# Two-layer block with gated linear recurrence, Conformer convolution and mixture of experts

A Trainium2 kernel in raw Bass, and a series of changes to it. Each change is traced through the code, then its result is given.

The sync engine streams weight units into a six-slot ring `raw`. The Scalar and Vector engines split each unit into high and low float32r parts, and the PE multiplies them as three products per tile. After the dense layers the Vector engine ranks the tokens by expert. Eight expert passes then gather tokens, run the gated feed-forward in seven chunks of 512 columns, and combine the result of the preceding pass into `h`; further passes run for experts with more than 128 tokens. The engines run separate queues over shared SBUF views, the PE, Scalar and Vector engines also over eight PSUM banks, and counting semaphores such as `unit_done`, `mul_done`, `al_done`, `act_turned` and `comb_added` order every access across engines.

## The inputs

The reference program's inputs, by name, type and shape:

~~~text
x: float32 [1, 256, 1024]
ev_norm_mix: float32 [1, 1024]
ev_w_in: float32 [1, 1024, 3584]
ev_conv_w: float32 [1, 3, 512]
hgrn_lower_bounds: float32 [3, 512]
ev_gnorm: float32 [1, 128]
ev_w_out: float32 [1, 1024, 1024]
ev_norm_ffn: float32 [1, 1024]
ev_ffn_w1: float32 [1, 1024, 2816]
ev_ffn_w3: float32 [1, 1024, 2816]
ev_ffn_w2: float32 [1, 2816, 1024]
od_norm_mix: float32 [1, 1024]
od_w_pw1: float32 [1, 1024, 2048]
od_b_pw1: float32 [1, 2048]
od_w_dw: float32 [1, 31, 1024]
od_b_dw: float32 [1, 1024]
od_ln_g: float32 [1, 1024]
od_ln_b: float32 [1, 1024]
od_w_pw2: float32 [1, 1024, 1024]
od_b_pw2: float32 [1, 1024]
od_norm_ffn: float32 [1, 1024]
od_router: float32 [1, 1024, 8]
od_moe_w1: float32 [1, 8, 1024, 3584]
od_moe_w3: float32 [1, 8, 1024, 3584]
od_moe_w2: float32 [1, 8, 3584, 1024]
final_norm: float32 [1024]
~~~

## The kernel

This version passes the check below. Parts that the changes do not touch are left out, as marked.

~~~python
from contextlib import ExitStack
import numpy as np
import concourse.bass as bass
from concourse import mybir
P = 128
F32 = mybir.dt.float32
F32R = mybir.dt.float32r
U8 = mybir.dt.uint8
U32 = mybir.dt.uint32
I32 = mybir.dt.int32
ALU = mybir.AluOpType
ACT = mybir.ActivationFunctionType
AX = mybir.AxisListType
EPS = 1e-6
T = 256
TT = T // P
D = 1024
KD = D // P
CONV = 512
HEADS = 4
TAPS = 3
CHUNK = 64
CONF_K = 31
FF = 2816
FE = 3584
E = 8
SLOTS = P
PAD = CONF_K - 1
UNIT = 2048
RAW = 6
SPLIT = 3
AHEAD = 2
N_IN, N_OUT, N_UP, N_DOWN, N_PW1, N_PW2 = 14, 4, 22, 11, 8, 4
U_OUT = N_IN
U_UP = U_OUT + N_OUT
U_DOWN = U_UP + N_UP
U_PW1 = U_DOWN + N_DOWN
U_PW2 = U_PW1 + N_PW1
DENSE = U_PW2 + N_PW2
CHUNKS = FE // 512
PER_PASS = 4 * CHUNKS + FE // 256
PAIRS = FF // 256
assert PER_PASS % RAW == 0 and U_UP % RAW == 0 and RAW % SPLIT == 0 and PER_PASS % SPLIT == 0
TURNS = PER_PASS // RAW
AX0, AB0, AC0, Q0, F0, I0, G0 = (512 * i for i in range(7))
IN_COLS = [F0, F0 + 256, Q0, Q0 + 256, I0, I0 + 256, G0, G0 + 256,
           AX0, AC0, AB0, AX0 + 256, AC0 + 256, AB0 + 256]
V_BDW, V_LNG, V_LNB, V_BA, V_BB, V_LOW, V_CW, V_DW = 0, 1, 2, 3, 4, 5, 8, 11
NV = V_DW + CONF_K
LEVELS = 8
CROSS = LEVELS
RC = 2 * E + 1
def constants():
    s, t = np.arange(P)[:, None], np.arange(P)[None, :]
    flat = [np.eye(P), s < t, np.ones((P, P)), np.broadcast_to(t, (P, P))]
    masks = [s == t]
    for b in (1 << np.arange(LEVELS - 1)):
        masks.append((s // (2 * b) == t // (2 * b)) & (s // b % 2 == 0) & (t // b % 2 == 1))
    return (np.concatenate([np.asarray(m, np.float32) for m in flat], 1),
            np.concatenate([np.asarray(m, np.float32) for m in masks], 1))
def build_program(nc, x, ev_norm_mix, ev_w_in, ev_conv_w, hgrn_lower_bounds, ev_gnorm, ev_w_out,
                  ev_norm_ffn, ev_ffn_w1, ev_ffn_w3, ev_ffn_w2, od_norm_mix, od_w_pw1, od_b_pw1,
                  od_w_dw, od_b_dw, od_ln_g, od_ln_b, od_w_pw2, od_b_pw2, od_norm_ffn, od_router,
                  od_moe_w1, od_moe_w3, od_moe_w2, final_norm, const_f32, const_masks, out):
    with ExitStack() as ctx:
        def sb(name, shape, dt=F32):
            return ctx.enter_context(nc.sbuf_tensor(name, shape, dt))
        def sem(name):
            return ctx.enter_context(nc.semaphore(name))
# ... lines 70 to 79 left out
        xs = sb("xs", [P, TT, D])
        work = sb("work", [P, 6144])
        row = sb("row", [P, D])
        cst = sb("cst", [P, 4 * P])
        masks = sb("masks", [P, LEVELS, P], U8)
        vecT = sb("vecT", [P, KD, NV])
        router = sb("router", [P, KD, E])
# ... lines 87 to 107 left out
        oh = sb("oh", [P, 2, TT, E])
        msk = sb("msk", [P, TT, E])
        rank = sb("rank", [P, TT, RC])
        gate = sb("gate", [P, TT, RC])
        counts = sb("counts", [P, E], I32)
        gate_slot = sb("gate_slot", [P, 1])
        ident, upper, ones, iota = (cst[:, P * i:P * (i + 1)] for i in range(4))
        gnorm_row = sb("gnorm_row", [P, P])
        dec = [xs[:, 0, :], xs[:, 1, :]]
        vec_rows = work[0:NV, 0:D]
        mask_rows = work[:, 2048:3072]
        k_t = work[:, 0:1024]
        bsum = work[:, 1024:2048]
        v_t = work[:, 2048:3072].rearrange("p (t c) -> p t c", t=TT)
        sc = work[:, 3072:4608].rearrange("p (b h t) -> p b h t", b=3, h=HEADS)
        keep = work[:, 3072:4096]
        ax = work[:, 4608:5120]
        upad = work[:, 5120:5636].rearrange("p (c t) -> p c t", c=2)
        gq = row[:, :].rearrange("p (t c) -> p t c", t=TT)
        yb = work[:, 0:1024].rearrange("p (t c) -> p t c", t=TT)
        osq = work[:, 1024:2048]
        up_s = [work[:, 512 * i:512 * (i + 1)] for i in range(3)]
        up_p = [work[:, 1536 + 512 * i:2048 + 512 * i] for i in range(3)]
        glu = work[:, 0:KD * (T + PAD)].rearrange("p (c t) -> p c t", c=KD)
        dwc = work[:, 2304:4352].rearrange("p (c t) -> p c t", c=KD)
        sg = [work[:, 4352:4864], work[:, 4864:5376]]
        zz = [work[:, 0:512], work[:, 512:1024]]
        xTf = work[:, 0:2048].rearrange("p (c t) -> p c t", c=KD)
        moe_s = [work[:, 0:512], work[:, 512:1024]]
        moe_p = [work[:, 1024:1536], work[:, 1536:2048]]
        selg = work[:, 2048:2304].rearrange("p (t s) -> p t s", t=TT)
        xg_hi, xg_lo = xT_hi[:, 0:D], xT_lo[:, 0:D]
        y_hi, y_lo = xT_hi[:, D:2 * D], xT_lo[:, D:2 * D]
        xs_hi = act_hi[:, FE:FE + 2 * D].rearrange("p (t c) -> p t c", t=TT)
        xs_lo = act_lo[:, FE:FE + 2 * D].rearrange("p (t c) -> p t c", t=TT)
        ps = ctx.enter_context(nc.psum_tensor("ps", [P, 8, 512], F32))
        landed = [sem(f"landed{i}") for i in range(RAW)]
        x_in = sem("x_in")
        cst_in = sem("cst_in")
        vec_in = sem("vec_in")
        row_in = sem("row_in")
# ... lines 149 to 156 left out
        xs_ready = sem("xs_ready")
        turned = sem("turned")
        xh_done = sem("xh_done")
        xl_done = sem("xl_done")
        vec_turned = sem("vec_turned")
        low_dif = sem("low_dif")
        masks_ready = sem("masks_ready")
        low_exp = sem("low_exp")
        dve_own = sem("dve_own")
        sig_done = sem("sig_done")
        fg_ready = sem("fg_ready")
        ln_done = sem("ln_done")
        k_ready = sem("k_ready")
        q_copied = sem("q_copied")
# ... lines 171 to 216 left out
        routed = sem("routed")
        sel_ready = sem("sel_ready")
        gathered = sem("gathered")
        gath_hi = sem("gath_hi")
        gath_lo = sem("gath_lo")
        moe_ready = sem("moe_ready")
        silu_done = sem("silu_done")
        mul_done = sem("mul_done")
        act_turned = sem("act_turned")
        ah_done = sem("ah_done")
        al_done = sem("al_done")
        selg_turned = sem("selg_turned")
        selT_done = sem("selT_done")
        yh_done = sem("yh_done")
        yl_done = sem("yl_done")
        comb_done = sem("comb_done")
        comb_added = sem("comb_added")
        fin_ready = sem("fin_ready")
        w_in, w_out = ev_w_in[0], ev_w_out[0]
        w1, w3, w2 = ev_ffn_w1[0], ev_ffn_w3[0], ev_ffn_w2[0]
        pw1, pw2 = od_w_pw1[0], od_w_pw2[0]
        def hi_unit(k):
            return w_hi[:, k % SPLIT, :]
        def lo_unit(k):
            return w_lo[:, k % SPLIT, :]
        def split_hi(act, k, turn=0):
            act.wait_ge(landed[k % RAW], 16 * turn + 16 * (k // RAW + 1))
            if k >= SPLIT:
                act.wait_ge(unit_done, RAW * turn + k - SPLIT + 1)
            act.activation(hi_unit(k), raw[:, k % RAW, :], ACT.Copy).then_inc(hi_done, 1)
        def split_lo(dve, k, turn=0):
            dve.wait_ge(hi_done, RAW * turn + k + 1)
            dve.tensor_tensor(lo_unit(k), raw[:, k % RAW, :], hi_unit(k).bitcast(F32),
                              ALU.subtract).then_inc(lo_done, 1)
        def load(sp, k, src, turn=0):
            if k >= RAW:
                sp.wait_ge(lo_done, RAW * turn + k - RAW + 1)
            sp.dma_start(raw[:, k % RAW, :].rearrange("p (r n) -> p r n", r=src.shape[1]),
                         src).then_inc(landed[k % RAW], 16)
        def cols(w, n0, n):
            return w[:, bass.ds(n0, n)].rearrange("(k p) n -> p k n", p=P)
        def rows(w, k0, k):
            return w[k0 * P:(k0 + k) * P, :].rearrange("(k p) n -> p k n", p=P)
        block = ctx.enter_context(nc.Block())
        @block.sync
        def _(sp):
            for t in range(TT):
                sp.dma_start(h[:, t, :], x[0, t * P:(t + 1) * P, :]).then_inc(x_in, 16)
            for k in range(N_IN):
                load(sp, k, cols(w_in, IN_COLS[k], 256))
            for j in range(N_OUT):
                load(sp, U_OUT + j, rows(w_out, 2 * j, 2))
            with sp.Fori(0, PAIRS // 3) as i:
                for m in range(3):
                    load(sp, U_UP + 2 * m, cols(w1, i * 768 + 256 * m, 256), i)
                    load(sp, U_UP + 2 * m + 1, cols(w3, i * 768 + 256 * m, 256), i)
            for j in range(PAIRS // 3 * 3, PAIRS):
                load(sp, U_UP + 2 * j, cols(w1, 256 * j, 256))
                load(sp, U_UP + 2 * j + 1, cols(w3, 256 * j, 256))
            for j in range(N_DOWN):
                load(sp, U_DOWN + j, rows(w2, 2 * j, 2))
            for j in range(N_PW1 // 2):
                load(sp, U_PW1 + 2 * j, cols(pw1, 256 * j, 256))
                load(sp, U_PW1 + 2 * j + 1, cols(pw1, D + 256 * j, 256))
            for j in range(N_PW2):
                load(sp, U_PW2 + j, rows(pw2, 2 * j, 2))
            def one(w, e):
                return w[0, bass.ds(e, 1)].rearrange("a k n -> (a k) n")
            def expert_loads(e, p):
                e1, e3, e2 = one(od_moe_w1, e), one(od_moe_w3, e), one(od_moe_w2, e)
                for k in range(PER_PASS):
                    if k < 4 * CHUNKS:
                        src = (e1 if k % 4 < 2 else e3)[k % 2 * 512:k % 2 * 512 + 512, k // 4 * 512:(k // 4 + 1) * 512]
                        src = src.rearrange("(k p) n -> p k n", p=P)
                    else:
                        src = rows(e2, 2 * (k - 4 * CHUNKS), 2)
                    load(sp, DENSE + k, src, TURNS * p)
            with sp.Fori(0, E) as e:
                expert_loads(e, e)
            sp.wait_ge(routed, 1)
            passes = sp.alloc_register("sp_passes")
            sp.reg_mov(passes, E)
            with sp.Fori(0, E) as e:
                n = sp.value_load(counts[0:1, bass.ds(e, 1)])
                with sp.If(n > SLOTS):
                    expert_loads(e, sp.snap(passes))
                    sp.reg_add(passes, passes, 1)
                with sp.Else():
                    sp.nop()
                sp.nop()
            for t in range(TT):
                sp.wait_ge(fin_ready, t + 1)
                sp.dma_start(out[0, t * P:(t + 1) * P, :], xs[:, t, :]).then_inc(out_done, 16)
            sp.wait_ge(out_done, 16 * TT)
        @block.gpsimd
        def _(pool):
            def load_row(vec):
                pool.dma_start(row[:, :], vec.to_broadcast([P, D])).then_inc(row_in, 16)
            def inverse_root(n, into, src, scale, cnt, m, m_ready, r_ready):
                pool.tensor_scalar(m, src, scale, EPS, ALU.mult, ALU.add).then_inc(m_ready, 1)
                pool.wait_ge(m_ready, n)
                pool.tensor_tensor(into, m, mhalf[:, 0:cnt], ALU.pow).then_inc(r_ready, 1)
            def norm(n):
                pool.wait_ge(sq_done, 2 * (n + 1))
                if n:
                    pool.wait_ge(xs_ready, 2 * n)
                inverse_root(n + 1, rstd[:, :], ss[:, :], 1.0 / D, TT, ms[:, :], ms_ready, rstd_ready)
            load_row(ev_norm_mix[0:1, :])
            pool.memset(mhalf[:, :], -0.5).then_inc(zeroed, 1)
            pool.wait_ge(zeroed, 1)
            norm(0)
            pool.wait_ge(o_sum, TT)
            pool.tensor_scalar(osq[:, 0:8], oss[:, :], 1.0 / P, EPS, ALU.mult, ALU.add).then_inc(o_ms, 1)
            pool.wait_ge(o_ms, 1)
            pool.tensor_tensor(orstd[:, :], osq[:, 0:8], mhalf[:, :], ALU.pow).then_inc(o_rstd, 1)
            pool.wait_ge(yb_ready, 2)
            load_row(ev_norm_ffn[0:1, :])
            norm(1)
            pool.wait_ge(xs_ready, 4)
            load_row(od_norm_mix[0:1, :])
            norm(2)
            pool.wait_ge(xs_ready, 6)
            load_row(od_b_pw2[0:1, :])
            pool.wait_ge(bias_added, 2)
            load_row(od_norm_ffn[0:1, :])
            pool.wait_ge(ln_var, 1)
            pool.tensor_scalar(ms[:, :], lnmv[:, :, 1], 1.0, EPS, ALU.mult, ALU.add).then_inc(ln_ms, 1)
            pool.wait_ge(ln_ms, 1)
            pool.tensor_tensor(rstd[:, :], ms[:, :], mhalf[:, 0:TT], ALU.pow).then_inc(ln_rstd, 1)
            pool.wait_ge(ln_ready, 2)
            norm(3)
            pool.wait_ge(xs_ready, 8)
            load_row(final_norm.unsqueeze(0))
            norm(4)
        @block.scalar
        def _(act):
            act.dma_start(cst[:, :], const_f32).then_inc(cst_in, 16)
            for r, v in ((V_BDW, od_b_dw), (V_LNG, od_ln_g), (V_LNB, od_ln_b)):
                act.dma_start(vec_rows[r:r + 1, :], v[0:1, :]).then_inc(vec_in, 16)
            act.dma_start(vec_rows[V_BA:V_BA + 2, :], od_b_pw1.rearrange("a (r c) -> (a r) c", r=2)).then_inc(vec_in, 16)
            act.dma_start(vec_rows[V_DW:V_DW + CONF_K, :], od_w_dw[0]).then_inc(vec_in, 16)
            for a in range(2):
                act.dma_start(vec_rows[V_LOW:V_LOW + 3, a * CONV:(a + 1) * CONV], hgrn_lower_bounds).then_inc(vec_in, 16)
                act.dma_start(vec_rows[V_CW:V_CW + TAPS, a * CONV:(a + 1) * CONV], ev_conv_w[0]).then_inc(vec_in, 16)
            act.dma_start(mask_rows, const_masks).then_inc(cst_in, 16)
            act.dma_start(router[:, :, :], od_router[0].rearrange("(k p) e -> p k e", p=P)).then_inc(cst_in, 16)
            act.dma_start(gnorm_row[:, :], ev_gnorm[0:1, :].to_broadcast([P, P])).then_inc(cst_in, 16)
            def squares(n):
                for t in range(TT):
                    if n == 0:
                        act.wait_ge(x_in, 16 * TT)
                    act.activation(xs[:, t, :], h[:, t, :], ACT.Square,
                                   accum_out=ss[:, t:t + 1]).then_inc(sq_done, 1)
            def turned_hi(n, b0):
                for j in range(4):
                    act.wait_ge(turned, 4 * n + j + 1)
                    act.activation(xT_hi[:, 512 * j:512 * (j + 1)], ps[:, b0 + j, :], ACT.Copy).then_inc(xh_done, 1)
            def tick(k):
                if k + AHEAD < DENSE:
                    split_hi(act, k + AHEAD)
# ... lines 377 to 382 left out
            for k in range(N_IN):
# ... lines 384 to 386 left out
                    act.activation(dec[0][:, 512 * k:512 * (k + 1)], ps[:, k, :], ACT.Sigmoid).then_inc(sig_done, 1)
                if k == 2:
                    act.wait_ge(fg_ready, 1)
                    act.activation(dec[1], dec[0], ACT.Ln).then_inc(ln_done, 1)
                if k == 3:
                    act.wait_ge(k_ready, 1)
                    act.wait_ge(ln_done, 1)
                    act.wait_ge(unit_done, 4)
                    act.activation(dec[0].rearrange("p (b n) -> p b n", b=2), ps[:, 2:4, :],
                                   ACT.Copy).then_inc(q_copied, 1)
                if k == 4:
                    act.wait_ge(masks_ready, 1)
                if k in (4, 5, 6, 7):
                    act.wait_ge(unit_done, k + 1)
                    into = (v_t if k < 6 else gq)[:, :, 256 * (k % 2):256 * (k % 2 + 1)]
                    act.activation(into, ps[:, k % 2, :].rearrange("p (t c) -> p t c", t=TT),
                                   ACT.Copy).then_inc(in_copied, 1)
                if k in (8, 11):
                    act.wait_ge(unit_done, k + 1)
                    if k == 11:
                        act.wait_ge(ya_lo, 1)
                    act.activation(ax, ps[:, 0 if k == 8 else 1, :], ACT.Copy).then_inc(in_copied, 1)
                if 4 <= k <= 11:
                    level = k - 3
# ... lines 411 to 416 left out
                if k == 12:
                    act.wait_ge(in_copied, 4)
                    act.activation(row[:, :], row[:, :], ACT.Silu).then_inc(g_silu, 1)
                    act.wait_ge(scored, 2 * LEVELS + 1)
                    act.activation(sc[:, 1, :, :], ps[:, 4, :].rearrange("p (h t) -> p h t", h=HEADS),
                                   ACT.Copy).then_inc(cross_copied, 1)
# ... lines 423 to 486 left out
            def gather_hi(n, r):
                act.wait_ge(gathered, 2 * n + r - 1)
                act.activation(xg_hi[:, 512 * r:512 * (r + 1)], ps[:, 5, :], ACT.Copy).then_inc(gath_hi, 1)
            def y_round(p):
                act.wait_ge(unit_done, PER_PASS * p + DENSE)
                act.wait_ge(selT_done, p + 1)
                act.wait_ge(comb_added, 2 * p + 1)
                act.activation(y_hi.rearrange("p (b n) -> p b n", b=2), ps[:, 6:8, :], ACT.Copy,
                               scale=gate_slot[:, 0:1]).then_inc(yh_done, 1)
            def expert_pass(p, own_gather, g_off):
                for k in range(AHEAD):
                    split_hi(act, DENSE + k, TURNS * p)
                y_round(p)
                if own_gather:
                    for r in range(2):
                        gather_hi(p + g_off, r)
                for k in range(PER_PASS):
                    if k + AHEAD < PER_PASS:
                        split_hi(act, DENSE + k + AHEAD, TURNS * p)
                    c = k // 4
                    if k < 4 * CHUNKS and k % 4 == 1:
                        act.wait_ge(unit_done, PER_PASS * p + DENSE + k + 1)
                        act.wait_ge(mul_done, CHUNKS * p + (c if c >= 2 else 1))
                        act.activation(moe_s[c % 2], ps[:, 2 * (c % 2), :], ACT.Silu).then_inc(silu_done, 1)
                    if k % 4 == 1 and 1 <= c <= CHUNKS:
                        act.wait_ge(act_turned, CHUNKS * p + c + 1)
                        act.activation(act_hi[:, 512 * (c - 1):512 * c], ps[:, 4, :], ACT.Copy).then_inc(ah_done, 1)
                    if not own_gather and k in (31, 35):
                        gather_hi(p + g_off + 1, (k - 31) // 4)
            for r in range(2):
                gather_hi(1, r)
            act.wait_ge(moe_ready, 1)
# ... lines 519 to 523 left out
            with act.Fori(0, E) as e:
                n = act.value_load(counts[0:1, bass.ds(e, 1)])
                with act.If(n > SLOTS):
                    expert_pass(act.snap(passes), True, 2)
                    act.reg_add(passes, passes, 1)
                with act.Else():
                    act.nop()
                act.nop()
            p = act.snap(passes)
            y_round(p)
            act.wait_ge(comb_added, 2 * p + 3)
            squares(4)
        @block.vector
        def _(dve):
            own = [0]
            def link(ins):
                own[0] += 1
                ins.then_inc(dve_own, 1)
                dve.wait_ge(dve_own, own[0])
            def tick(k):
                if k + AHEAD < DENSE:
                    split_lo(dve, k + AHEAD)
            def norm_rows(n):
                dve.wait_ge(rstd_ready, n + 1)
                dve.wait_ge(row_in, 16 * (n + 1 + (n >= 3)))
                for t in range(TT):
                    dve.scalar_tensor_tensor(xs[:, t, :], h[:, t, :], rstd[:, t:t + 1], row[:, :],
                                             ALU.mult, ALU.mult).then_inc(xs_ready if n < 4 else fin_ready, 1)
            def turned_lo(n, b0):
                for j in range(4):
                    dve.wait_ge(xh_done, 4 * n + j + 1)
                    dve.tensor_tensor(xT_lo[:, 512 * j:512 * (j + 1)], ps[:, b0 + j, :],
                                      xT_hi[:, 512 * j:512 * (j + 1)].bitcast(F32), ALU.subtract).then_inc(xl_done, 1)
            def residual(n, banks):
                for t in range(TT):
                    for half in range(2):
                        part = h[:, t, 512 * half:512 * (half + 1)]
                        ins = dve.tensor_tensor(part, part, ps[:, banks + 2 * t + half, :], ALU.add)
                        ins.then_inc(res_added, 1)
            for k in range(AHEAD):
                split_lo(dve, k)
            norm_rows(0)
            dve.wait_ge(cst_in, 64)
            dve.tensor_copy(masks[:, :, :], mask_rows.rearrange("p (l t) -> p l t", l=LEVELS)).then_inc(masks_ready, 1)
            dve.wait_ge(vec_turned, 1)
            link(dve.tensor_copy(vecT[:, :, :], ps[:, 0, 0:KD * NV].rearrange("p (k v) -> p k v", k=KD)))
            low = [vecT[:, 0:4, V_LOW + i] for i in range(3)]
            link(dve.tensor_tensor(lowm[:, :], low[0], low[1], ALU.max))
            link(dve.tensor_tensor(lowm[:, :], lowm[:, :], low[2], ALU.max))
            for i in range(3):
# ... lines 574 to 585 left out
            def exponents(level):
# ... lines 587 to 589 left out
                if level < CROSS:
# ... lines 591 to 595 left out
                    if b < CHUNK:
                        ins = dve.tensor_tensor(e4[:, :, 1, :], s4[:, :, 1, :], end, ALU.subtract)
                    else:
                        ins = dve.tensor_copy(e4[:, :, 1, :], s4[:, :, 1, :])
                    ins.then_inc(e_ready, 1)
                else:
                    e4 = to.rearrange("p (h c t) -> p h c t", h=HEADS, c=4)
                    s4 = bsum.rearrange("p (h c t) -> p h c t", h=HEADS, c=4)
# ... lines 604 to 607 left out
            def decay(level):
                dve.wait_ge(exp_done, level)
                n, b = (512 // (1 << (level - 1)), 1 << (level - 1)) if level < CROSS else (HEADS, P)
                e4 = dec[level % 2].rearrange("p (n a b) -> p n a b", n=n, a=2)
                k4 = k_t.rearrange("p (n a b) -> p n a b", n=n, a=2)
# ... lines 613 to 615 left out
            def pick(level):
                for t in range(TT):
                    dve.wait_ge(scored, 2 * level + t + 1)
                    dve.copy_predicated(sc[:, 2 * t, :, :], masks[:, level, :].unsqueeze(1).to_broadcast([P, HEADS, P]),
                                        ps[:, 4 + t, :].rearrange("p (h t) -> p h t", h=HEADS)).then_inc(masked, 1)
            def conv_half(half):
# ... lines 622 to 628 left out
                for tap in range(TAPS):
                    for c in range(2):
                        wt = vecT[:, 2 * half + c, V_CW + tap:V_CW + tap + 1]
                        if tap == 0:
                            ins = dve.tensor_scalar(a2[:, c, :], upad[:, c, 0:T], wt, None, ALU.mult)
                        else:
                            ins = dve.scalar_tensor_tensor(a2[:, c, :], upad[:, c, tap:tap + T], wt, a2[:, c, :],
                                                           ALU.mult, ALU.add)
# ... lines 637 to 639 left out
            def gate_half(half):
                dve.wait_ge(unit_done, 11 + 3 * half)
                dve.tensor_tensor(ax, ax, ps[:, half, :], ALU.mult).then_inc(ab_read, 1)
                dve.wait_ge(ya_hi, half + 1)
                dve.tensor_tensor(act_lo[:, 512 * half:512 * (half + 1)], ax,
                                  act_hi[:, 512 * half:512 * (half + 1)].bitcast(F32), ALU.subtract).then_inc(ya_lo, 1)
            for k in range(N_IN):
# ... lines 647 to 655 left out
                if k == 2:
                    dve.wait_ge(ln_done, 1)
                    link(dve.tensor_tensor_scan(bsum, keep, dec[1], 0.0, ALU.mult, ALU.add))
                    exponents(1)
# ... lines 660 to 675 left out
                if k == 12:
                    dve.wait_ge(cst_in, 64)
                    dve.wait_ge(g_silu, 1)
                    link(dve.tensor_tensor(row[:, :].rearrange("p (g c) -> p g c", c=P),
# ... lines 680 to 732 left out
            def conv_taps(n):
                for c, tap in todo[:n]:
# ... lines 735 to 737 left out
                    if tap == 0:
                        ins = dve.tensor_scalar(dwc[:, c, :], glu[:, c, 0:T], wt, vecT[:, c, V_BDW:V_BDW + 1],
                                                ALU.mult, ALU.add)
                    else:
                        ins = dve.scalar_tensor_tensor(dwc[:, c, :], glu[:, c, tap:tap + T], wt, dwc[:, c, :],
                                                       ALU.mult, ALU.add)
# ... lines 744 to 800 left out
            link(ins)
            dve.tensor_tensor(msk[:, :, :], oh[:, 0, :, :], oh[:, 1, :, :], ALU.add).then_inc(mask_ready, 1)
            dve.wait_ge(ge_done, 1)
            link(dve.tensor_scalar(gd[:, :], ge[:, :], 1.0, None, ALU.add))
            link(dve.reciprocal(g12[:, :, 0], gd[:, :]))
            link(dve.tensor_tensor(g12[:, :, 1], ge[:, :], g12[:, :, 0], ALU.mult))
            for t in range(TT):
                ins = dve.tensor_scalar(gate[:, t, 0:E], oh[:, 0, t, :], g12[:, t, 0:1], None, ALU.mult)
            link(ins)
            for t in range(TT):
                ins = dve.scalar_tensor_tensor(gate[:, t, 0:E], oh[:, 1, t, :], g12[:, t, 1:2], gate[:, t, 0:E],
                                               ALU.mult, ALU.add)
            link(ins)
            dve.tensor_copy(gate[:, :, E + 1:RC], gate[:, :, 0:E])
            dve.memset(gate[:, :, E:E + 1], 0.0).then_inc(mul_done, 1)
            dve.memset(rank[:, :, E:E + 1], -1.0).then_inc(al_done, 1)
            dve.wait_ge(rank_done, 1)
            dve.wait_ge(mask_ready, 1)
            ranks = ps[:, 1, 0:TT * E].rearrange("p (t e) -> p t e", t=TT)
            for t in range(TT):
                ins = dve.scalar_tensor_tensor(rank[:, t, 0:E], ranks[:, t, :], 1.0, msk[:, t, :], ALU.add, ALU.mult)
            link(ins)
            link(dve.tensor_scalar(rank[:, :, 0:E], rank[:, :, 0:E], -1.0, None, ALU.add))
            link(dve.tensor_scalar(rank[:, :, E + 1:RC], rank[:, :, 0:E], float(-SLOTS), None, ALU.add))
            dve.tensor_copy(counts[:, :], ps[:, 1, TT * E:(TT + 1) * E]).then_inc(routed, 1)
            def select(col):
                for t in range(TT):
                    at = rank[:, t, bass.ds(col, 1)]
                    dve.tensor_scalar(selg[:, t, :], iota, at, gate[:, t, bass.ds(col, 1)], ALU.is_equal, ALU.mult)
                    ins = dve.tensor_scalar(sel[:, t, :], iota, at, None, ALU.is_equal)
                ins.then_inc(sel_ready, 1)
            def gather_lo(n, r):
                dve.wait_ge(gath_hi, 2 * n + r - 1)
                dve.tensor_tensor(xg_lo[:, 512 * r:512 * (r + 1)], ps[:, 5, :],
                                  xg_hi[:, 512 * r:512 * (r + 1)].bitcast(F32), ALU.subtract).then_inc(gath_lo, 1)
            def y_rest(p):
                dve.wait_ge(yh_done, p + 1)
                dve.scalar_tensor_tensor(y_lo.rearrange("p (b n) -> p b n", b=2), ps[:, 6:8, :], gate_slot[:, 0:1],
                                         y_hi.rearrange("p (b n) -> p b n", b=2).bitcast(F32),
                                         ALU.mult, ALU.subtract).then_inc(yl_done, 1)
            def add_combined(p, t):
                dve.wait_ge(comb_done, 2 * p + t + 1)
                for half in range(2):
                    part = h[:, t, 512 * half:512 * (half + 1)]
                    ins = dve.tensor_tensor(part, part, ps[:, 5 - half, :], ALU.add)
                ins.then_inc(comb_added, 1)
            def expert_pass(p, e, own_gather, g_off):
                for k in range(AHEAD):
                    split_lo(dve, DENSE + k, TURNS * p)
                y_rest(p)
                if own_gather:
                    select(e)
                    for r in range(2):
                        gather_lo(p + g_off, r)
                for k in range(PER_PASS):
                    if k + AHEAD < PER_PASS:
                        split_lo(dve, DENSE + k + AHEAD, TURNS * p)
                    c = k // 4
                    if k % 4 == 1 and 1 <= c <= CHUNKS:
                        dve.wait_ge(ah_done, CHUNKS * p + c)
                        dve.tensor_tensor(act_lo[:, 512 * (c - 1):512 * c], ps[:, 4, :],
                                          act_hi[:, 512 * (c - 1):512 * c].bitcast(F32), ALU.subtract).then_inc(al_done, 1)
                    if k < 4 * CHUNKS and k % 4 == 3:
                        dve.wait_ge(unit_done, PER_PASS * p + DENSE + k + 1)
                        dve.wait_ge(silu_done, CHUNKS * p + c + 1)
                        dve.wait_ge(act_turned, CHUNKS * p + (c if c >= 2 else 1))
                        dve.tensor_tensor(moe_p[c % 2], moe_s[c % 2], ps[:, 2 * (c % 2) + 1, :],
                                          ALU.mult).then_inc(mul_done, 1)
                    if k == 4:
                        add_combined(p, 0)
                    if k == 8:
                        add_combined(p, 1)
                    if k == 16:
                        dve.wait_ge(selg_turned, p + 1)
                        dve.reduce_sum(gate_slot[:, :], ps[:, 5, 0:T], AX.X)
                        dve.tensor_scalar(selT[:, :], ps[:, 5, 0:T], 0.0, None, ALU.is_gt).then_inc(selT_done, 1)
                    if not own_gather and k == 20:
                        select(e + 1)
                    if not own_gather and k in (31, 35):
                        gather_lo(p + g_off + 1, (k - 31) // 4)
            dve.memset(ps[:, 6:8, :], 0.0).then_inc(moe_ready, 1)
            dve.memset(gate_slot[:, :], 0.0).then_inc(comb_added, 1)
            dve.memset(selT[:, :].bitcast(F32), 0.0).then_inc(selT_done, 1)
            select(0)
            for r in range(2):
                gather_lo(1, r)
            with dve.Fori(0, E) as e:
                expert_pass(e, e, False, 1)
# ... lines 889 to 891 left out
            with dve.Fori(0, E) as e:
                n = dve.value_load(counts[0:1, bass.ds(e, 1)])
                with dve.If(n > SLOTS):
                    expert_pass(dve.snap(passes), e + (E + 1), True, 2)
                    dve.reg_add(passes, passes, 1)
                with dve.Else():
# ... lines 898 to 905 left out
        def _(pe):
            def three(into, a_hi, a_lo, b_hi, b_lo, start, stop):
                pe.matmul(into, a_hi, b_hi, start=start, stop=False)
                pe.matmul(into, a_hi, b_lo, start=False, stop=False)
                return pe.matmul(into, a_lo, b_hi, start=False, stop=stop)
# ... lines 911 to 945 left out
            def score(level):
                if level == 0:
                    pe.wait_ge(q_copied, 1)
                    pe.wait_ge(k_ready, 1)
                else:
                    pe.wait_ge(dec_ready, level)
                a = k_t if level == 0 else dec[level % 2]
                b = dec[level % 2]
                for t in range(TT):
                    if level:
                        pe.wait_ge(masked, 2 * (level - 1) + t + 1)
                    for hd in range(HEADS):
                        at = slice(T * hd + P * t, T * hd + P * (t + 1))
                        ins = pe.matmul(ps[:, 4 + t, P * hd:P * (hd + 1)], a[:, at], b[:, at], start=True, stop=True)
                    ins.then_inc(scored, 1)
            pe.wait_ge(cst_in, 64)
            pe.wait_ge(vec_in, 16 * 9)
            for c in range(KD):
# ... lines 964 to 969 left out
            for k in range(N_IN):
# ... lines 971 to 988 left out
                if k == 12:
                    pe.wait_ge(dec_ready, CROSS)
                    pe.wait_ge(masked, 2 * LEVELS)
                    for hd in range(HEADS):
                        ins = pe.matmul(ps[:, 4, P * hd:P * (hd + 1)], dec[0][:, T * hd:T * hd + P],
                                        dec[0][:, T * hd + P:T * (hd + 1)], start=True, stop=True)
                    ins.then_inc(scored, 1)
            pe.wait_ge(cross_copied, 1)
            for hd in range(HEADS):
                at = slice(P * hd, P * (hd + 1))
                ins = pe.matmul(ps[:, 6, at], sc[:, 0, hd, :], v_t[:, 0, at], start=True, stop=True)
            ins.then_inc(o_done, 1)
            for hd in range(HEADS):
                at = slice(P * hd, P * (hd + 1))
                pe.matmul(ps[:, 7, at], sc[:, 1, hd, :], v_t[:, 0, at], start=True, stop=False)
                ins = pe.matmul(ps[:, 7, at], sc[:, 2, hd, :], v_t[:, 1, at], start=False, stop=True)
            ins.then_inc(o_done, 1)
            pe.wait_ge(ya_lo, 2)
# ... lines 1007 to 1020 left out
            def up_pair(m, i=0, first=False):
                if not first:
                    pe.wait_ge(up_mul, 3 * i + m - 2)
                by_channel(U_UP + 2 * m, 2 * (m % 3), i)
                by_channel(U_UP + 2 * m + 1, 2 * (m % 3) + 1, i)
            for m in range(3):
                up_pair(m, 0, True)
            with pe.Fori(1, PAIRS // 3) as i:
                for m in range(3):
# ... lines 1030 to 1062 left out
            for t in range(TT):
                for c in range(KD):
                    ins = pe.matmul(ps[:, 0, E * t:E * (t + 1)], xTf[:, c, P * t:P * (t + 1)], router[:, c, :],
                                    start=c == 0, stop=c == KD - 1)
            ins.then_inc(logits_done, 1)
            pe.wait_ge(mask_ready, 1)
            pe.matmul(ps[:, 1, 0:E], upper, msk[:, 0, :], start=True, stop=True).then_inc(act_turned, 1)
            pe.matmul(ps[:, 1, E:2 * E], ones, msk[:, 0, :], start=True, stop=False)
            pe.matmul(ps[:, 1, E:2 * E], upper, msk[:, 1, :], start=False, stop=True)
            pe.matmul(ps[:, 1, 2 * E:3 * E], ones, msk[:, 0, :], start=True, stop=False)
            pe.matmul(ps[:, 1, 2 * E:3 * E], ones, msk[:, 1, :], start=False, stop=True).then_inc(rank_done, 1)
            def gather(n, r, ready):
                pe.wait_ge(sel_ready, ready)
# ... lines 1076 to 1081 left out
                        ins = pe.matmul(ps[:, 5, P * c:P * (c + 1)], xs_lo[:, t, ch], sel[:, t, :],
                                        start=False, stop=t == TT - 1)
                ins.then_inc(gathered, 1)
            def combine(p, t):
                if t == 0:
                    pe.wait_ge(yl_done, p + 1)
                    pe.wait_ge(comb_added, 2 * p + 1)
                    pe.wait_ge(al_done, CHUNKS * p + 1)
                else:
                    pe.wait_ge(comb_added, 2 * p + 2)
                for half in range(2):
                    at = slice(512 * half, 512 * (half + 1))
                    pe.matmul(ps[:, 5 - half, :], selT[:, P * t:P * (t + 1)], y_hi[:, at], start=True, stop=False)
                    ins = pe.matmul(ps[:, 5 - half, :], selT[:, P * t:P * (t + 1)], y_lo[:, at], start=False, stop=True)
                ins.then_inc(comb_done, 1)
            def expert_pass(p, own_gather, g_off):
                if own_gather:
                    pe.wait_ge(selT_done, p + 1)
                    for r in range(2):
                        gather(p + g_off, r, p + g_off)
                pe.wait_ge(gath_lo, 2 * (p + g_off))
                for k in range(PER_PASS):
                    c = k // 4
                    if k < 4 * CHUNKS:
                        if k % 4 == 0:
                            pe.wait_ge(mul_done, CHUNKS * p + (c if c >= 2 else 1))
                        pe.wait_ge(lo_done, PER_PASS * p + DENSE + k + 1)
                        for r in range(4):
                            ch = 4 * (k % 2) + r
                            at = slice(SLOTS * ch, SLOTS * (ch + 1))
                            wt = slice(512 * r, 512 * (r + 1))
                            ins = three(ps[:, 2 * (c % 2) + (k % 4) // 2, :], xg_hi[:, at], xg_lo[:, at],
                                        hi_unit(DENSE + k)[:, wt], lo_unit(DENSE + k)[:, wt], ch == 0, ch == KD - 1)
                        ins.then_inc(unit_done, 1)
                    else:
                        j = k - 4 * CHUNKS
                        if j == 0:
                            pe.wait_ge(yl_done, p + 1)
                        pe.wait_ge(al_done, CHUNKS * p + j // 2 + 2)
                        pe.wait_ge(lo_done, PER_PASS * p + DENSE + k + 1)
                        for r in range(2):
                            at = slice(SLOTS * (2 * j + r), SLOTS * (2 * j + r + 1))
                            for half in range(2):
                                wt = slice(D * r + 512 * half, D * r + 512 * (half + 1))
                                ins = three(ps[:, 6 + half, :], act_hi[:, at], act_lo[:, at],
                                            hi_unit(DENSE + k)[:, wt], lo_unit(DENSE + k)[:, wt],
                                            j == 0 and r == 0, k == PER_PASS - 1 and r == 1)
                        ins.then_inc(unit_done, 1)
                    if k == 3:
                        combine(p, 0)
                    if k == 7:
                        pe.wait_ge(al_done, CHUNKS * p + 2)
                        combine(p, 1)
                    if k % 4 == 1 and 1 <= c <= CHUNKS:
                        pe.wait_ge(mul_done, CHUNKS * p + c + 1)
                        if c == 1:
                            pe.wait_ge(comb_added, 2 * p + 2)
                        elif c == 2:
                            pe.wait_ge(comb_added, 2 * p + 3)
                        else:
                            pe.wait_ge(al_done, CHUNKS * p + c)
                        for i in range(4):
                            ins = pe.transpose(ps[:, 4, P * i:P * (i + 1)], moe_p[(c - 1) % 2][:, P * i:P * (i + 1)], ident)
                        ins.then_inc(act_turned, 1)
                    if k == 15:
                        pe.wait_ge(sel_ready, p + g_off)
                        for t in range(TT):
                            ins = pe.transpose(ps[:, 5, P * t:P * (t + 1)], selg[:, t, :], ident)
                        ins.then_inc(selg_turned, 1)
                    if not own_gather and k == 31:
                        pe.wait_ge(selT_done, p + 2)
                        gather(p + g_off + 1, 0, p + g_off + 1)
                    if not own_gather and k == 35:
                        gather(p + g_off + 1, 1, p + g_off + 1)
# ... lines 1156 to 1163 left out
            with pe.Fori(0, E) as e:
                n = pe.value_load(counts[0:1, bass.ds(e, 1)])
                with pe.If(n > SLOTS):
                    expert_pass(pe.snap(passes), True, 2)
                    pe.reg_add(passes, passes, 1)
                with pe.Else():
# ... lines 1170 to 1174 left out
_INS = ['x', 'ev_norm_mix', 'ev_w_in', 'ev_conv_w', 'hgrn_lower_bounds', 'ev_gnorm', 'ev_w_out',
# ... lines 1176 to 1178 left out
def kernel(**inputs):
    import concourse.bacc as bacc
    from concourse.bass_utils import run_bass_kernel_spmd
    nc = bacc.Bacc("TRN2", target_bir_lowering=False, num_devices=1, dynamic_dma_scratch_size=2048)
    arrays = {f"in_{name}": np.ascontiguousarray(inputs[name]) for name in _INS}
    arrays["in_const_f32"], arrays["in_const_masks"] = constants()
    args = [nc.dram_tensor(name, a.shape, mybir.dt.from_np(a.dtype), kind="ExternalInput").ap()
            for name, a in arrays.items()]
    args.append(nc.dram_tensor("out_0", (1, T, D), F32, kind="ExternalOutput").ap())
    build_program(nc, *args)
    r = run_bass_kernel_spmd(nc, [arrays], core_ids=[0])
    return r.results[0]["out_0"]
~~~

## The check

Each version is built for the chip and then run in the instruction-level simulator with its race detector on. The run must end, and the outputs must be finite and agree with the reference within bounds. A version can fail by a data race (a PSUM bank conflict among them), a semaphore race, a deadlock, NaN or inf, wrong values, a read of memory that it has not written, or a refusal by the build. The simulator fills memory that was never written with NaN and refuses most reads of bytes that still belong to an earlier tile.

## Change 1, to the kernel above

~~~diff
--- before.py
+++ after.py
@@ -531,7 +531,7 @@
                 act.nop()
             p = act.snap(passes)
             y_round(p)
-            act.wait_ge(comb_added, 2 * p + 3)
+            act.wait_ge(comb_added, 2 * p + 2)
             squares(4)
         @block.vector
         def _(dve):
~~~

The change lowers the count of `comb_added` that the Scalar engine awaits before `squares(4)` from `2 * p + 3` to `2 * p + 2`. Two things are to be checked: whether `squares(4)` reads `h[:, 1, :]` only after the last `add_combined(p, 1)` has written it, and whether the awaited count, with the increment on the `gate_slot` memset included, stands for every addition that `squares(4)` needs.

`squares(4)` issues two Square activations; the second reads `h[:, 1, :]`. It contains no further wait, because `act.wait_ge(x_in, 16 * TT)` serves only `n == 0`. The writer of `h[:, 1, :]` is `add_combined(p, 1)`, which awaits `comb_done` at `2 * p + 2`. That count comes from `combine(p, 1)`, whose matmuls stand behind `pe.wait_ge(comb_added, 2 * p + 2)`. The lowered wait names the same count, so it lets `squares(4)` go at the moment when the PE may only begin the products for the second half of the tokens.

`comb_added` gets one increment from the memset of `gate_slot` and two per round. With eight passes, `p` is 8 at the end and the count before the last round is 17. `add_combined(8, 0)` makes it 18, and `add_combined(8, 1)` makes it 19. The awaited count is now 18, which leaves the second addition out.

The Scalar engine's read of `h[:, 1, :]` and the Vector engine's two additions into it are therefore unordered. This is a data race, and the squares may lack the last addition.

Verdict: it fails with a data race.

Result: the version failed with a data race.

~~~text
RaceCondition: Single-core race (core 0)
WRITE(h) without proper synchronization with prior op READ(h) which is Activation instruction #648, but this WRITE is only synchronized with Activation instructions through #646.
Prior Instruction I-1897 : ACT Activation out=[dt.float32@xs_set+1024:[[2048, 128], [1, 1024]], dt.float32@ss_set+1:[[2, 128], [1, 1]]] in=[dt.float32@h_set+1024:[[2048, 128], [1, 1024]], 0, 1, 0] func=ActivationFunctionType.Square  update:S[sq_done]++1
Current Instruction I-3539 : DVE TensorTensor wait:S[comb_done]>=R[DVE_tmp_3536] out=[dt.float32@h_set+1024:[[2048, 128], [1, 512]]] in=[dt.float32@h_set+1024:[[2048, 128], [1, 512]], dt.float32@ps_set+2560:[[4096, 128], [1, 512]]] op=AluOpType.add 
~~~

## Change 2, to the kernel above

~~~diff
--- before.py
+++ after.py
@@ -490,7 +490,7 @@
             def y_round(p):
                 act.wait_ge(unit_done, PER_PASS * p + DENSE)
                 act.wait_ge(selT_done, p + 1)
-                act.wait_ge(comb_added, 2 * p + 1)
+                act.wait_ge(comb_added, 2 * p)
                 act.activation(y_hi.rearrange("p (b n) -> p b n", b=2), ps[:, 6:8, :], ACT.Copy,
                                scale=gate_slot[:, 0:1]).then_inc(yh_done, 1)
             def expert_pass(p, own_gather, g_off):
@@ -506,10 +506,10 @@
                     c = k // 4
                     if k < 4 * CHUNKS and k % 4 == 1:
                         act.wait_ge(unit_done, PER_PASS * p + DENSE + k + 1)
-                        act.wait_ge(mul_done, CHUNKS * p + (c if c >= 2 else 1))
+                        act.wait_ge(mul_done, CHUNKS * p + (c - 1 if c >= 2 else 0))
                         act.activation(moe_s[c % 2], ps[:, 2 * (c % 2), :], ACT.Silu).then_inc(silu_done, 1)
                     if k % 4 == 1 and 1 <= c <= CHUNKS:
-                        act.wait_ge(act_turned, CHUNKS * p + c + 1)
+                        act.wait_ge(act_turned, CHUNKS * p + c)
                         act.activation(act_hi[:, 512 * (c - 1):512 * c], ps[:, 4, :], ACT.Copy).then_inc(ah_done, 1)
                     if not own_gather and k in (31, 35):
                         gather_hi(p + g_off + 1, (k - 31) // 4)
@@ -531,7 +531,7 @@
                 act.nop()
             p = act.snap(passes)
             y_round(p)
-            act.wait_ge(comb_added, 2 * p + 3)
+            act.wait_ge(comb_added, 2 * p + 2)
             squares(4)
         @block.vector
         def _(dve):
@@ -812,8 +812,8 @@
                                                ALU.mult, ALU.add)
             link(ins)
             dve.tensor_copy(gate[:, :, E + 1:RC], gate[:, :, 0:E])
-            dve.memset(gate[:, :, E:E + 1], 0.0).then_inc(mul_done, 1)
-            dve.memset(rank[:, :, E:E + 1], -1.0).then_inc(al_done, 1)
+            dve.memset(gate[:, :, E:E + 1], 0.0)
+            dve.memset(rank[:, :, E:E + 1], -1.0)
             dve.wait_ge(rank_done, 1)
             dve.wait_ge(mask_ready, 1)
             ranks = ps[:, 1, 0:TT * E].rearrange("p (t e) -> p t e", t=TT)
@@ -863,7 +863,7 @@
                     if k < 4 * CHUNKS and k % 4 == 3:
                         dve.wait_ge(unit_done, PER_PASS * p + DENSE + k + 1)
                         dve.wait_ge(silu_done, CHUNKS * p + c + 1)
-                        dve.wait_ge(act_turned, CHUNKS * p + (c if c >= 2 else 1))
+                        dve.wait_ge(act_turned, CHUNKS * p + (c - 1 if c >= 2 else 0))
                         dve.tensor_tensor(moe_p[c % 2], moe_s[c % 2], ps[:, 2 * (c % 2) + 1, :],
                                           ALU.mult).then_inc(mul_done, 1)
                     if k == 4:
@@ -879,7 +879,7 @@
                     if not own_gather and k in (31, 35):
                         gather_lo(p + g_off + 1, (k - 31) // 4)
             dve.memset(ps[:, 6:8, :], 0.0).then_inc(moe_ready, 1)
-            dve.memset(gate_slot[:, :], 0.0).then_inc(comb_added, 1)
+            dve.memset(gate_slot[:, :], 0.0)
             dve.memset(selT[:, :].bitcast(F32), 0.0).then_inc(selT_done, 1)
             select(0)
             for r in range(2):
@@ -1066,7 +1066,7 @@
                                     start=c == 0, stop=c == KD - 1)
             ins.then_inc(logits_done, 1)
             pe.wait_ge(mask_ready, 1)
-            pe.matmul(ps[:, 1, 0:E], upper, msk[:, 0, :], start=True, stop=True).then_inc(act_turned, 1)
+            pe.matmul(ps[:, 1, 0:E], upper, msk[:, 0, :], start=True, stop=True)
             pe.matmul(ps[:, 1, E:2 * E], ones, msk[:, 0, :], start=True, stop=False)
             pe.matmul(ps[:, 1, E:2 * E], upper, msk[:, 1, :], start=False, stop=True)
             pe.matmul(ps[:, 1, 2 * E:3 * E], ones, msk[:, 0, :], start=True, stop=False)
@@ -1085,10 +1085,10 @@
             def combine(p, t):
                 if t == 0:
                     pe.wait_ge(yl_done, p + 1)
+                    pe.wait_ge(comb_added, 2 * p)
+                    pe.wait_ge(al_done, CHUNKS * p)
+                else:
                     pe.wait_ge(comb_added, 2 * p + 1)
-                    pe.wait_ge(al_done, CHUNKS * p + 1)
-                else:
-                    pe.wait_ge(comb_added, 2 * p + 2)
                 for half in range(2):
                     at = slice(512 * half, 512 * (half + 1))
                     pe.matmul(ps[:, 5 - half, :], selT[:, P * t:P * (t + 1)], y_hi[:, at], start=True, stop=False)
@@ -1104,7 +1104,7 @@
                     c = k // 4
                     if k < 4 * CHUNKS:
                         if k % 4 == 0:
-                            pe.wait_ge(mul_done, CHUNKS * p + (c if c >= 2 else 1))
+                            pe.wait_ge(mul_done, CHUNKS * p + (c - 1 if c >= 2 else 0))
                         pe.wait_ge(lo_done, PER_PASS * p + DENSE + k + 1)
                         for r in range(4):
                             ch = 4 * (k % 2) + r
@@ -1117,7 +1117,7 @@
                         j = k - 4 * CHUNKS
                         if j == 0:
                             pe.wait_ge(yl_done, p + 1)
-                        pe.wait_ge(al_done, CHUNKS * p + j // 2 + 2)
+                        pe.wait_ge(al_done, CHUNKS * p + j // 2 + 1)
                         pe.wait_ge(lo_done, PER_PASS * p + DENSE + k + 1)
                         for r in range(2):
                             at = slice(SLOTS * (2 * j + r), SLOTS * (2 * j + r + 1))
@@ -1130,16 +1130,16 @@
                     if k == 3:
                         combine(p, 0)
                     if k == 7:
-                        pe.wait_ge(al_done, CHUNKS * p + 2)
+                        pe.wait_ge(al_done, CHUNKS * p + 1)
                         combine(p, 1)
                     if k % 4 == 1 and 1 <= c <= CHUNKS:
-                        pe.wait_ge(mul_done, CHUNKS * p + c + 1)
+                        pe.wait_ge(mul_done, CHUNKS * p + c)
                         if c == 1:
+                            pe.wait_ge(comb_added, 2 * p + 1)
+                        elif c == 2:
                             pe.wait_ge(comb_added, 2 * p + 2)
-                        elif c == 2:
-                            pe.wait_ge(comb_added, 2 * p + 3)
                         else:
-                            pe.wait_ge(al_done, CHUNKS * p + c)
+                            pe.wait_ge(al_done, CHUNKS * p + c - 1)
                         for i in range(4):
                             ins = pe.transpose(ps[:, 4, P * i:P * (i + 1)], moe_p[(c - 1) % 2][:, P * i:P * (i + 1)], ident)
                         ins.then_inc(act_turned, 1)
~~~

The change removes the starting increments of `mul_done`, `al_done`, `act_turned` and `comb_added` and lowers the waits on them in the expert passes. Two things are to be checked: whether `y_round(0)` reads `gate_slot` only after its memset has written it, and whether every wait on those four semaphores still stands for the same event in every pass as before.

`y_round(0)` still awaits `act.wait_ge(selT_done, p + 1)`, a count of 1. The memset of `selT` that gives it directly follows the memset of `gate_slot`. The Trainium skill ("PSUM — Partial Sum Buffer") states that the VectorE queue is strict FIFO, so this increment stands for both memsets.

From zero, each pass adds seven to `mul_done`, `act_turned` and `al_done`, and two to `comb_added`. The multiply of chunk `c - 2` reaches `7p + c - 1`, as PE and Silu await. The transposes of chunk `c - 1` reach `7p + c`, as the `act_hi` copy awaits. The subtraction of chunk `j // 2` reaches `7p + j // 2 + 1`. The two additions reach `2p + 1` and `2p + 2`, as `c == 1`, `c == 2` and `squares(4)` await. Each total and its wait fell by one together.

In pass 0 some waits become 0. The PE still awaits `gath_lo` at 2, reached behind the `gate`, `rank` and `selT` memsets, and `combine(0, 0)` awaits `yl_done`. Silu and multiply await `unit_done` of that pass, so each event stays ordered.

Verdict: it passes the check.

Result: the version passed the check.

## Change 3, on top of change 2

~~~diff
--- before.py
+++ after.py
@@ -57,7 +57,7 @@
     for b in (1 << np.arange(LEVELS - 1)):
         masks.append((s // (2 * b) == t // (2 * b)) & (s // b % 2 == 0) & (t // b % 2 == 1))
     return (np.concatenate([np.asarray(m, np.float32) for m in flat], 1),
-            np.concatenate([np.asarray(m, np.float32) for m in masks], 1))
+            np.concatenate([np.asarray(m, np.uint8) for m in masks], 1))
 def build_program(nc, x, ev_norm_mix, ev_w_in, ev_conv_w, hgrn_lower_bounds, ev_gnorm, ev_w_out,
                   ev_norm_ffn, ev_ffn_w1, ev_ffn_w3, ev_ffn_w2, od_norm_mix, od_w_pw1, od_b_pw1,
                   od_w_dw, od_b_dw, od_ln_g, od_ln_b, od_w_pw2, od_b_pw2, od_norm_ffn, od_router,
@@ -115,7 +115,6 @@
         gnorm_row = sb("gnorm_row", [P, P])
         dec = [xs[:, 0, :], xs[:, 1, :]]
         vec_rows = work[0:NV, 0:D]
-        mask_rows = work[:, 2048:3072]
         k_t = work[:, 0:1024]
         bsum = work[:, 1024:2048]
         v_t = work[:, 2048:3072].rearrange("p (t c) -> p t c", t=TT)
@@ -160,7 +159,6 @@
         xl_done = sem("xl_done")
         vec_turned = sem("vec_turned")
         low_dif = sem("low_dif")
-        masks_ready = sem("masks_ready")
         low_exp = sem("low_exp")
         dve_own = sem("dve_own")
         sig_done = sem("sig_done")
@@ -220,6 +218,8 @@
         gath_hi = sem("gath_hi")
         gath_lo = sem("gath_lo")
         moe_ready = sem("moe_ready")
+        g_done = sem("g_done")
+        u_done = sem("u_done")
         silu_done = sem("silu_done")
         mul_done = sem("mul_done")
         act_turned = sem("act_turned")
@@ -227,6 +227,7 @@
         al_done = sem("al_done")
         selg_turned = sem("selg_turned")
         selT_done = sem("selT_done")
+        y_done = sem("y_done")
         yh_done = sem("yh_done")
         yl_done = sem("yl_done")
         comb_done = sem("comb_done")
@@ -358,7 +359,7 @@
             for a in range(2):
                 act.dma_start(vec_rows[V_LOW:V_LOW + 3, a * CONV:(a + 1) * CONV], hgrn_lower_bounds).then_inc(vec_in, 16)
                 act.dma_start(vec_rows[V_CW:V_CW + TAPS, a * CONV:(a + 1) * CONV], ev_conv_w[0]).then_inc(vec_in, 16)
-            act.dma_start(mask_rows, const_masks).then_inc(cst_in, 16)
+            act.dma_start(masks[:, :, :], const_masks.rearrange("p (l t) -> p l t", l=LEVELS)).then_inc(cst_in, 16)
             act.dma_start(router[:, :, :], od_router[0].rearrange("(k p) e -> p k e", p=P)).then_inc(cst_in, 16)
             act.dma_start(gnorm_row[:, :], ev_gnorm[0:1, :].to_broadcast([P, P])).then_inc(cst_in, 16)
             def squares(n):
@@ -394,8 +395,6 @@
                     act.wait_ge(unit_done, 4)
                     act.activation(dec[0].rearrange("p (b n) -> p b n", b=2), ps[:, 2:4, :],
                                    ACT.Copy).then_inc(q_copied, 1)
-                if k == 4:
-                    act.wait_ge(masks_ready, 1)
                 if k in (4, 5, 6, 7):
                     act.wait_ge(unit_done, k + 1)
                     into = (v_t if k < 6 else gq)[:, :, 256 * (k % 2):256 * (k % 2 + 1)]
@@ -563,8 +562,6 @@
             for k in range(AHEAD):
                 split_lo(dve, k)
             norm_rows(0)
-            dve.wait_ge(cst_in, 64)
-            dve.tensor_copy(masks[:, :, :], mask_rows.rearrange("p (l t) -> p l t", l=LEVELS)).then_inc(masks_ready, 1)
             dve.wait_ge(vec_turned, 1)
             link(dve.tensor_copy(vecT[:, :, :], ps[:, 0, 0:KD * NV].rearrange("p (k v) -> p k v", k=KD)))
             low = [vecT[:, 0:4, V_LOW + i] for i in range(3)]
~~~

The change makes the masks uint8 on the host, loads them straight into `masks`, drops `mask_rows` and `masks_ready`, and declares three semaphores. Two things are to be checked: whether the DMA into `masks` has landed before `copy_predicated` in `pick` reads it, and whether the Scalar engine's writes to `v_t` and `gq` from `k == 4` on stay ordered after earlier accesses without `masks_ready`.

Four DMAs increment `cst_in` by 16 each: `cst`, `masks`, `router` and `gnorm_row`. The PE's `pe.wait_ge(cst_in, 64)` therefore needs all four complete. That wait directly follows the definition of `score`, so every matmul that increments `scored` is queued behind it. `pick` awaits `scored` at `2 * level + t + 1` before `copy_predicated`, so the masks have landed. Source and tile are both uint8, 1024 bytes per partition, and the copy needs no cast.

`v_t` is `work[:, 2048:3072]`, exactly the columns that `mask_rows` had. The views used beside it are `vec_rows` and `k_t` at 0:1024, `bsum` at 1024:2048 and `keep`, `sc` and `upad` from 3072 on, so `v_t` has no earlier access left.

`gq` is `row`, last read by the second instruction of `norm_rows(0)`, which also writes `xs[:, 1, :]`. At `k == 2` the Scalar engine overwrites that as `dec[1]`. In the passing version it starts from, `masks_ready` was awaited only at `k == 4`, so this order never rested on it. The lines before `k == 4` are unchanged, and `gq` is written later in the same queue.

Verdict: it passes the check.

Result: the version passed the check.

## Change 4, on top of change 2

~~~diff
--- before.py
+++ after.py
@@ -1066,7 +1066,7 @@
                                     start=c == 0, stop=c == KD - 1)
             ins.then_inc(logits_done, 1)
             pe.wait_ge(mask_ready, 1)
-            pe.matmul(ps[:, 1, 0:E], upper, msk[:, 0, :], start=True, stop=True)
+            pe.matmul(ps[:, 1, 0:E], upper, msk[:, 0, :], start=True, stop=True).then_inc(act_turned, 1)
             pe.matmul(ps[:, 1, E:2 * E], ones, msk[:, 0, :], start=True, stop=False)
             pe.matmul(ps[:, 1, E:2 * E], upper, msk[:, 1, :], start=False, stop=True)
             pe.matmul(ps[:, 1, 2 * E:3 * E], ones, msk[:, 0, :], start=True, stop=False)
~~~

The change makes the first rank matmul, which writes `ps[:, 1, 0:E]`, increment `act_turned` by one. Two things are to be checked: whether the copy into `act_hi` reads `ps[:, 4, :]` only after that chunk's four transposes have completed, and whether the multiply into `moe_p[c % 2]` overwrites it only after the transposes of chunk `c - 2` have read it.

In the version it starts from, `act_turned` counts only the chunk transposes, and the `act_hi` copy awaits `CHUNKS * p + c`. Now the rank matmul makes the count 1 before pass 0, so the copy at `c == 1` finds its count of 1 met. Its queue has then awaited `unit_done` for unit 5 through the Silu. Unit 5 needs `lo_done` from a split that the Vector engine issues at its `k == 3`.

At its `k == 4` the Vector engine runs `add_combined(0, 0)`, which for `half` 1 reads `ps[:, 4, :]`. The transposes that await this addition come on the PE behind unit 5, and the copy no longer awaits them. Both engines read bank 4 with nothing between them: a PSUM bank conflict, and the copy may take products of `combine(0, 0)` instead of the transposes.

The multiply of chunk `c` also awaits `unit_done` for unit `4c + 3`, while the transposes of chunk `c - 2` stand at `k == 4c - 3`. Matmuls complete in program order by the Trainium skill ("TensorE: Matmul & The Clock Gate"), so `moe_p` stays ordered.

Verdict: it fails with a data race.

Result: the version failed with a data race.

~~~text
PsumBankConflict: PSUM bank conflict (core 0): Activation READ(ps) and the earlier DVE READ(ps) both use PSUM bank 4, partitions 0-31, and nothing orders them: the earlier instruction is DVE instruction #541 and engine Activation is only synchronized with DVE instructions through #537. Two engines may not access one 2048-byte PSUM bank within the same 32-partition quadrant at the same time, reads included and whether or not their bytes overlap (here partitions 0-127 on DVE and 0-127 on Activation): the bank is one single-ported RAM per partition and the hardware does not arbitrate. On trn2 the NEFF runs to completion and NRT reports TRAINIUM_NC_ERROR_TYPE_PSUM_COLLISION (NRT_EXEC_COMPLETED_WITH_ERR, code 1004), a colliding read can return corrupted data and a colliding Activation or DVE write is mostly dropped; measured for every pairing of a PE write, an Activation read or write and a DVE read or write in one block, clean across quadrants and across banks. Order the two with a semaphore wait, or put them on different banks. (neuron-cc's scheduler fences such pairs, in a pass concourse does not run; Tile serializes the accesses to each PSUM bank.)
[cut]
~~~

## Change 5, to the kernel above

~~~diff
--- before.py
+++ after.py
@@ -490,7 +490,7 @@
             def y_round(p):
                 act.wait_ge(unit_done, PER_PASS * p + DENSE)
                 act.wait_ge(selT_done, p + 1)
-                act.wait_ge(comb_added, 2 * p + 1)
+                act.wait_ge(comb_added, 2 * p)
                 act.activation(y_hi.rearrange("p (b n) -> p b n", b=2), ps[:, 6:8, :], ACT.Copy,
                                scale=gate_slot[:, 0:1]).then_inc(yh_done, 1)
             def expert_pass(p, own_gather, g_off):
~~~

The change lowers the count of `comb_added` that `y_round(p)` awaits from `2 * p + 1` to `2 * p`. Two things are to be checked: whether `y_round(p)` overwrites `y_hi` only after `combine(p - 1, 1)` has finished reading it, and whether `gate_slot` holds the value for that round, from its memset or from `reduce_sum`, before the activation reads it as `scale`.

`combine(p - 1, 1)` reads `y_hi` at the PE's `k == 7` of pass `p - 1`. `y_round(p)` still awaits `unit_done` at `PER_PASS * p + DENSE`, which is `42p + 63` and takes in all 42 units of that pass. Units 8 to 41 stand behind the combine, and the Trainium skill ("PSUM — Partial Sum Buffer") states that matmuls start and complete in program order. At `k == 9` of that pass the PE also awaits `comb_added` at `2 * (p - 1) + 3`, which is `2p + 1`, the very count given up; units 10 to 41 come after it. For `p` of 0 no combine has run. `y_hi` is overwritten only after its last read.

For `p` of 0, the memset of `gate_slot` is followed in the FIFO Vector queue by the memset of `selT`, which increments `selT_done`. `y_round(0)` awaits 1 of it. In later rounds `reduce_sum` writes `gate_slot` at `k == 16`, and the next instruction increments `selT_done`. The memset and `p` passes give `p + 1`, exactly what `act.wait_ge(selT_done, p + 1)` demands, so `scale` holds that round's value.

Verdict: it passes the check.

Result: the version passed the check.
